# A change to a kernel

A Trainium2 kernel in raw Bass. Each change is traced through the code before it is run; then its result is given, and at the end why.

## The inputs

From the reference program:

~~~python
D_MODEL = 1024
BATCH = 1
SEQ = 512
DEPTH = 1
D_MIX = D_MODEL
D_ATTN = D_MIX // 2
N_ATTN_HEADS = 8
HEAD_DIM = D_ATTN // N_ATTN_HEADS
D_CONV = D_MIX - D_ATTN
CONV_WIDTH = 31
Q_BLOCK = 128
D_IN_PROJ = 3 * D_ATTN + N_ATTN_HEADS + 2 * D_CONV
N_KEYS = 128
N_EXPERTS = N_KEYS * N_KEYS
PEER_HEADS = 8
PEER_QUERY_DIM = 256
PEER_HALF = PEER_QUERY_DIM // 2
PEER_TOPK = 16
PEER_CHUNK = 128
D_PLE = 256
EPS = 1e-6
LN_EPS = 1e-5
kernel_name = "hymba_fox_conformer_peer_layer"
_drawn_inputs = setup_inputs
def setup_inputs(seed: int = 0) -> dict:
    key = jax.random.key(seed)
    ks = jax.random.split(key, 24)
    f32 = jnp.float32
    nrm = lambda k, shape, sc: jax.random.normal(k, shape, f32) * sc
    gain = lambda k, shape: 1.0 + 0.05 * jax.random.normal(k, shape, f32)
    L = DEPTH
    return {
        "x": nrm(ks[0], (BATCH, SEQ, D_MODEL), 1.0),
        "p": nrm(ks[1], (DEPTH, BATCH, SEQ, D_PLE), 1.0),
        "ln_mix": gain(ks[2], (L, D_MODEL)),
        "w_in": nrm(ks[3], (L, D_MODEL, D_IN_PROJ), D_MODEL ** -0.5),
        "b_fgate": 2.0 + 0.5 * jax.random.normal(ks[4], (L, N_ATTN_HEADS), f32),
        "q_norm": gain(ks[5], (L, HEAD_DIM)),
        "k_norm": gain(ks[6], (L, HEAD_DIM)),
        "conv_w": nrm(ks[7], (L, CONV_WIDTH, 1, D_CONV), CONV_WIDTH ** -0.5),
        "conv_b": nrm(ks[8], (L, D_CONV), 0.02),
        "conv_ln_g": gain(ks[9], (L, D_CONV)),
        "conv_ln_b": nrm(ks[10], (L, D_CONV), 0.02),
        "attn_out_norm": gain(ks[11], (L, D_ATTN)),
        "conv_out_norm": gain(ks[12], (L, D_CONV)),
        "w_out": nrm(ks[13], (L, D_MIX, D_MODEL), D_MIX ** -0.5),
        "ln_ffn": gain(ks[14], (L, D_MODEL)),
        "w_peer_q": nrm(ks[15], (L, D_MODEL, PEER_HEADS * PEER_QUERY_DIM), D_MODEL ** -0.5),
        "sub_keys1": nrm(ks[16], (L, N_KEYS, PEER_HALF), PEER_HALF ** -0.5),
        "sub_keys2": nrm(ks[17], (L, N_KEYS, PEER_HALF), PEER_HALF ** -0.5),
        "expert_u": nrm(ks[18], (L, N_EXPERTS, D_MODEL), D_MODEL ** -0.5),
        "expert_v": nrm(ks[19], (L, N_EXPERTS, D_MODEL), PEER_HEADS ** -0.5),
        "ln_pl": gain(ks[20], (L, D_MODEL)),
        "w_pl_gate": nrm(ks[21], (L, D_MODEL, D_MODEL), D_MODEL ** -0.5),
        "w_pl_proj": nrm(ks[22], (L, D_PLE, D_MODEL), D_PLE ** -0.5),
    }
def setup_inputs(seed=0):
    import zlib
    import numpy as np
    out = dict(_drawn_inputs(seed))
    spreads = {}
    factors = {'conv_ln_b': 3.472, 'ln_pl': 8.0}
    for name, (base, spread) in spreads.items():
        noise = np.random.default_rng([zlib.crc32(name.encode()), seed]).standard_normal(out[name].shape)
        drawn = base * np.exp(spread * noise) if base else spread * noise
        out[name] = __import__('jax').numpy.asarray(drawn.astype(out[name].dtype))
    for name, factor in factors.items():
        out[name] = (out[name] * factor).astype(out[name].dtype)
    return out
~~~

## The kernel

This version passes the check below. Parts that the changes do not touch are left out, as marked.

~~~python
from contextlib import ExitStack
import concourse.bass as bass
from concourse import mybir
from concourse.alu_op_type import AluOpType as ALU
F32, F32R, BF16, U32 = mybir.dt.float32, mybir.dt.float32r, mybir.dt.bfloat16, mybir.dt.uint32
ACT = mybir.ActivationFunctionType
AX = mybir.AxisListType
P = 128
D = 1024
S = 512
TT = S // P
KC = D // P
DA = 512
CC = DA // P
H = 8
DH = DA // H
CW = 31
PH = 8
TOP = 16
NK = 128
PLE = 256
EPS, LN_EPS = 1e-6, 1e-5
NEG = -1e38
PROJ = 0
GLU = PROJ + PLE // P
FG = GLU + 2 * CC
QK = FG + 1
VV = QK + 2 * CC
WO = VV + CC
# ... lines 30 to 41 left out
UNITS = P // 8
C_LNMIX, C_LNFFN, C_LNPL, C_YG = 0, KC, 2 * KC, 3 * KC
C_QN = 4 * KC
C_KN = C_QN + 1
C_BF = C_KN + 1
# ... lines 47 to 52 stand in the diff
    ctx = ExitStack()
    with ctx:
        def sb(name, shape, dt=F32):
            return ctx.enter_context(nc.sbuf_tensor(name, shape, dt))
        def sem(name):
            return ctx.enter_context(nc.semaphore(name))
# ... lines 59 to 66 left out
        ident = sb("ident", [P, P])
        iota = sb("iota", [P, P])
        epsc = sb("epsc", [P, 2])
# ... lines 70 to 74 left out
        diag = sb("diag", [P, TT, 2, P])
        xf = sb("xf", [P, 2, S])
        junk = sb("junk", [P, D])
        ps = ctx.enter_context(nc.psum_tensor("ps", [P, 8, S], F32))
        front = ctx.enter_context(ExitStack())
# ... lines 80 to 92 stand in the diff
        bn = fb("bn", [P, TT, 6])
        mv = fb("mv", [P, TT, 2])
        lsd = fb("lsd", [P, TT])
        lrs = fb("lrs", [P, TT])
        with ExitStack() as only_projection:
            def ob(name, shape, dt=F32):
                return only_projection.enter_context(nc.sbuf_tensor(name, shape, dt))
            p_raw = ob("p_raw", [P, PLE // P, S])
            p_hi = ob("p_hi", [P, PLE // P, S], F32R)
            p_lo = ob("p_lo", [P, PLE // P, S], F32R)
        qk = fb("qk", [P, 2 * CC, S])
        with ExitStack() as before_attention:
            def ob(name, shape, dt=F32):
# ... lines 106 to 122 stand in the diff
            return peer.enter_context(nc.sbuf_tensor(name, shape, dt))
        kT = eb("kT", [P, 2, NK])
        qp = eb("qp", [P, 2, S])
        hout = eb("hout", [P, RING, S])
# ... lines 127 to 168 left out
        p_in, col_in, row_in, key_in = (sem(n) for n in ("p_in", "col_in", "row_in", "key_in"))
        x_in = [sem(f"x_in{t}") for t in range(TT)]
        w_in = [sem(f"w_in{i}") for i in range(RING)]
        consts = sem("consts")
        qgain_done = sem("qgain_done")
        hi_done, lo_done = sem("hi_done"), sem("lo_done")
        mm_done = sem("mm_done")
        p_hi_done, p_lo_done = sem("p_hi_done"), sem("p_lo_done")
        pp_act, pp_dve = sem("pp_act"), sem("pp_dve")
        NORMS = ("x", "y", "h1", "h2")
        sq_done = {n: sem("sq_" + n) for n in NORMS}
        ms_done = {n: sem("ms_" + n) for n in NORMS}
        sd_done = {n: sem("sd_" + n) for n in NORMS}
        rs_done = {n: sem("rs_" + n) for n in NORMS}
        diag_done = {n: sem("diag_" + n) for n in NORMS}
        tr_done = {n: sem("tr_" + n) for n in NORMS}
        xf_done = {n: sem("xf_" + n) for n in NORMS}
# ... lines 186 to 200 stand in the diff
        h_stored = [sem(f"h_stored{i}") for i in range(RING)]
        st_done, st_used, rt_a, vd_done, vexp_done, egb_done = (
            sem(n) for n in ("st_done", "st_used", "routing_steps", "vd_done", "vexp_done", "egb_done"))
        egs_done, eg_tr, egT_done, ghi_done, glo_done = (
            sem(n) for n in ("egs_done", "eg_tr", "egT_done", "ghi_done", "glo_done"))
        oh_done, g_mm, g_out = (sem(n) for n in ("oh_done", "g_mm", "g_out"))
        g_stored = [sem("g_stored0"), sem("g_stored1")]
        hq_in, gq_in = [sem("hq_in0"), sem("hq_in1")], [sem("gq_in0"), sem("gq_in1")]
        zero_done, acc_open = sem("zero_done"), sem("acc_open")
        cf_done, chi_done, clo_done = sem("cf_done"), sem("chi_done"), sem("clo_done")
        sg_done, sgp_pre, ov_done = sem("sg_done"), sem("sgp_pre"), sem("ov_done")
        out_done = [sem(f"out_done{i}") for i in range(4)]
# ... lines 213 to 216 left out
        def split_hi(act, s, g=None):
# ... lines 218 to 222 left out
            act.activation(whi[:, slot(s)], raw[:, slot(s)], ACT.Copy).then_inc(hi_done, 1)
        def split_lo(dve, s, g=None):
# ... lines 225 to 227 left out
            dve.tensor_tensor(wlo[:, slot(s)], raw[:, slot(s)], whi[:, slot(s)], ALU.subtract).then_inc(lo_done, 1)
        def u_tile(pe, s, bank, g=None):
# ... lines 230 to 232 left out
            for k in range(KC):
                pe.matmul(ps[:, bank], wl[:, k], ahi[:, k], start=(k == 0), stop=False)
                pe.matmul(ps[:, bank], wh[:, k], alo[:, k], start=False, stop=False)
                last = pe.matmul(ps[:, bank], wh[:, k], ahi[:, k], start=False, stop=(k == KC - 1))
            last.then_inc(mm_done, 1)
        def v_tile(pe, s, a_hi, a_lo, first, final, g=None):
            wait(pe, lo_done, s + 1, g)
            for t in range(TT):
                tok = slice(t * P, (t + 1) * P)
                for n, (a, w) in enumerate(((a_lo, whi), (a_hi, wlo), (a_hi, whi))):
                    for half in range(2):
                        last = pe.matmul(ps[:, 2 * t + half], a[:, tok], w[:, slot(s), half * S:(half + 1) * S],
                                         start=(first and n == 0), stop=(final and n == 2))
            last.then_inc(mm_done, 1)
        def norm_src(name, t, g):
            if name == "y":
                return (att, yc)[g][:, t]
# ... lines 250 to 254 left out
        def norm_act_squares(act, name, t):
            n = NORMS.index(name)
            for g in range(groups(name)):
                act.activation(junk[:, g * width(name):(g + 1) * width(name)], norm_src(name, t, g), ACT.Square,
                               accum_out=ss[:, n, t, g:g + 1]).then_inc(sq_done[name], 1)
        def norm_act_root(act, name, t):
            n, G = NORMS.index(name), groups(name)
            act.wait_ge(ms_done[name], t + 1)
            act.activation(sd[:, n, t, :G], ms[:, n, t, :G], ACT.Sqrt).then_inc(sd_done[name], 1)
        def norm_dve_mean(dve, name, t):
            n, G = NORMS.index(name), groups(name)
            dve.wait_ge(sq_done[name], G * (t + 1))
            dve.tensor_scalar(ms[:, n, t, :G], ss[:, n, t, :G], 1.0 / width(name), EPS, ALU.mult,
                              ALU.add).then_inc(ms_done[name], 1)
        def norm_dve_diag(dve, name, t):
            n, G = NORMS.index(name), groups(name)
            dve.wait_ge(sd_done[name], t + 1)
            dve.reciprocal(rs[:, n, t, :G], sd[:, n, t, :G]).then_inc(rs_done[name], 1)
            dve.wait_ge(rs_done[name], t + 1)
            for g in range(G):
                dve.tensor_scalar(diag[:, t, g], ident[:], rs[:, n, t, g:g + 1], None,
                                  ALU.mult).then_inc(diag_done[name], 1)
        def norm_pe(pe, name, t):
            G = groups(name)
            for b in range(2):
                g = b if G == 2 else 0
                pe.wait_ge(diag_done[name], G * t + g + 1)
                for c in range(4):
                    col = c if G == 2 else 4 * b + c
                    last = pe.matmul(ps[:, 2 * t + b, c * P:(c + 1) * P],
                                     norm_src(name, t, g)[:, col * P:(col + 1) * P], diag[:, t, g],
                                     start=True, stop=True)
                last.then_inc(tr_done[name], 1)
# ... lines 288 to 290 left out
        def norm_dve_gain(dve, name, n):
# ... lines 292 to 296 left out
            dve.tensor_tensor(xf[:, n % 2].rearrange("p (c t) -> p c t", c=4),
                              ps[:, n].rearrange("p (c t) -> p c t", c=4),
                              colc[:, g0:g0 + 4].unsqueeze(2).broadcast_to([P, 4, P]),
                              ALU.mult).then_inc(xf_done[name], 1)
        def norm_act_hi(act, name, n):
            act.wait_ge(xf_done[name], n + 1)
            act.activation(norm_dst(ahi, n // 2, n % 2), xf[:, n % 2].rearrange("p (c t) -> p c t", c=4),
                           ACT.Copy).then_inc(nhi_done[name], 1)
        def norm_dve_lo(dve, name, n):
            dve.wait_ge(nhi_done[name], n + 1)
            dve.tensor_tensor(norm_dst(alo, n // 2, n % 2), xf[:, n % 2].rearrange("p (c t) -> p c t", c=4),
                              norm_dst(ahi, n // 2, n % 2), ALU.subtract).then_inc(nlo_done[name], 1)
        def norm_dve_split(dve, name):
            for n in range(2 * TT + 1):
                if n < 2 * TT:
# ... lines 312 to 317 stand in the diff
                return []
            at = [0, 1, 2][(j - 4) % 3] + 4 * ((j - 4) // 3)
            return [at, at + 1] if (j - 4) % 3 == 2 else [at]
        block = ctx.enter_context(nc.Block())
        @block.sync
        def _(sp):
# ... lines 324 to 335 left out
            sp.dma_start(lnrows[:], rows).then_inc(row_in, 16)
# ... lines 337 to 374 left out
                t, half = n // 2, n % 2
                sp.wait_ge(ov_done, n + 1)
                sp.dma_start(out[t * P:(t + 1) * P, half * S:(half + 1) * S], ov[:, n % 4]).then_inc(out_done[n % 4], 16)
            for i in range(4):
# ... lines 379 to 413 stand in the diff
                               ACT.Copy).then_inc(vt_done, 1)
            act.wait_ge(p_in, 16)
            act.activation(p_hi[:], p_raw[:], ACT.Copy).then_inc(p_hi_done, 1)
            for s in range(2):
# ... lines 418 to 428 left out
            for b in range(4):
                act.activation(pp[:, b // 2, (b % 2) * S:(b % 2 + 1) * S], ps[:, b], ACT.Copy).then_inc(pp_act, 1)
            for s in range(RING, GLU + LEAD):
# ... lines 432 to 435 left out
            act.wait_ge(consts, N_CONSTS)
            for s in range(GLU, WO):
                split_hi(act, s + LEAD)
                if s < FG:
                    if (s - GLU) % 2 == 0:
                        c = (s - GLU) // 2
# ... lines 442 to 444 left out
                        act.activation(sig[:, c % 2], ps[:, 0], ACT.Sigmoid).then_inc(sig_done, 1)
                elif s == FG:
                    act.wait_ge(mm_done, s + 1)
                    act.activation(fz[:, 0], ps[0:H, 0], ACT.Identity,
                                   bias=colc[0:H, C_BF:C_BF + 1]).then_inc(f_act, 1)
                    act.wait_ge(f_act, 1)
                    act.activation(fz[:, 1], fz[:, 0], ACT.Abs).then_inc(f_act, 1)
                    act.wait_ge(f_act, 2)
                    act.activation(fz[:, 2], fz[:, 1], ACT.Exp, scale=-1.0).then_inc(f_act, 1)
                    act.wait_ge(f_act, 3)
                    act.activation(fz[:, 3], fz[:, 2], ACT.Ln, bias=1.0).then_inc(f_act, 1)
                elif s < VV:
                    n = s - QK
                    act.wait_ge(mm_done, s + 1)
# ... lines 459 to 475 stand in the diff
                    act.activation(vT[:, n % 2], ps[:, s % 2], ACT.Copy).then_inc(vT_done, 1)
# ... lines 477 to 499 stand in the diff
                norm_act_squares(act, "y", t)
            for t in range(TT):
                norm_act_root(act, "y", t)
            act.wait_ge(mm_done, WO)
# ... lines 504 to 516 left out
            for s in range(PQ, EU + 1):
                n = s - PQ
                if s < EU:
# ... lines 520 to 523 left out
                    act.activation(qp[:, n % 2], ps[:, s % 2], ACT.Copy).then_inc(u_free, 1)
                if n >= 1:
                    act.wait_ge(sc_mm, n)
                    act.activation(sc[:, :, (n - 1) * NK:n * NK],
                                   ps[:, 2 + (n - 1) % 2].rearrange("p (t k) -> p t k", t=TT),
                                   ACT.Copy).then_inc(sc_done, 1)
# ... lines 530 to 536 left out
            def routing_turn(it, g=None):
                if it >= 1:
                    wait(act, st_used, it, g, 1)
                act.activation(st[:], sc[:, turn(it, g, 1)].rearrange("p (h k) -> p h k", k=NK),
                               ACT.Copy).then_inc(st_done, 1)
# ... lines 542 to 545 left out
                act.activation(vd[:], vd[:], ACT.Exp).then_inc(vexp_done, 1)
# ... lines 547 to 614 left out
            for n in range(2 * TT):
                if n >= 2:
                    act.wait_ge(ov_done, n - 1)
                act.activation(sg[:, n % 2], ps[:, n], ACT.Sigmoid).then_inc(sg_done, 1)
        @block.vector
        def _(dve):
            dve.wait_ge(p_hi_done, 1)
            dve.tensor_tensor(p_lo[:], p_raw[:], p_hi[:], ALU.subtract).then_inc(p_lo_done, 1)
# ... lines 623 to 626 left out
            dve.wait_ge(consts, N_CONSTS)
# ... lines 628 to 634 left out
            for s in range(RING, GLU + LEAD):
                split_lo(dve, s)
            dve.wait_ge(col_in, 16)
            dve.tensor_scalar(qgain[:], colc[:, C_QN:C_QN + 1], DH ** -0.5, None, ALU.mult).then_inc(qgain_done, 1)
            norm_dve_split(dve, "x")
            conv = [0]
            def conv_taps(count, channels):
                for _ in range(count):
                    n = conv[0]
                    if n >= channels * CW:
                        return
                    conv[0] += 1
                    c, w = n // CW, n % CW
                    src = glu[:, c, w:w + S]
                    tap = colc[:, C_CW + c * CW + w:C_CW + c * CW + w + 1]
                    if w == 0:
                        dve.wait_ge(glu_done, c + 1)
                        dve.tensor_scalar(cy[:, c], src, tap, colc[:, C_CB + c:C_CB + c + 1], ALU.mult,
                                          ALU.add).then_inc(conv_done, 1)
                    else:
# ... lines 655 to 670 stand in the diff
                if s < FG and (s - GLU) % 2 == 1:
                    c = (s - GLU) // 2
                    dve.wait_ge(mm_done, s + 1)
                    dve.wait_ge(sig_done, c + 1)
                    dve.tensor_tensor(glu[:, c, CW - 1:], ps[:, 1], sig[:, c % 2], ALU.mult).then_inc(glu_done, 1)
                if s == FG + 1:
                    dve.wait_ge(f_act, 4)
                    dve.scalar_tensor_tensor(fz[:, 1], fz[:, 0], 0.0, fz[:, 3], ALU.min,
                                             ALU.subtract).then_inc(negf_done, 1)
# ... lines 680 to 709 stand in the diff
                    n = (q + 1) * P
# ... lines 711 to 744 stand in the diff
                norm_dve_diag(dve, "y", t)
            norm_dve_split(dve, "y")
            for s in range(WO, WO + KC):
                split_lo(dve, s + LEAD)
            dve.wait_ge(mm_done, WO + KC)
            for t in range(TT):
                dve.tensor_tensor(xs[:, t].rearrange("p (b n) -> p b n", b=2), ps[:, 2 * t:2 * t + 2],
                                  xs[:, t].rearrange("p (b n) -> p b n", b=2), ALU.add).then_inc(h1_done, 1)
# ... lines 753 to 760 left out
            def routing_turn(it, g=None):
                n = [0]
                def step(ins):
                    n[0] += 1
                    ins.then_inc(rt_a, 1)
                    return n[0]
                def need(k):
                    dve.wait_ge(rt_a, k)
                def top16(top_at, idx_at, src, rest):
                    k = [step(dve.max(top_at(r)[:, 0:8], src(r))) for r in range(len(rest))]
                    need(k[-1])
                    k = [step(dve.match_replace(rest[r], top_at(r)[:, 0:8], src(r), NEG)) for r in range(len(rest))]
                    for r in range(len(rest)):
                        step(dve.max_index(idx_at(r)[:, 0:8], top_at(r)[:, 0:8], src(r)))
                    need(k[-1])
                    k = [step(dve.max(top_at(r)[:, 8:16], rest[r])) for r in range(len(rest))]
                    need(k[-1])
                    for r in range(len(rest)):
                        last = step(dve.max_index(idx_at(r)[:, 8:16], top_at(r)[:, 8:16], rest[r]))
                    return last
                def candidates(h0):
                    shape = [P, PH // 2, TOP, TOP]
                    return step(dve.tensor_tensor(
                        cand[:], v16[:, h0:h0 + 4, 0].unsqueeze(3).broadcast_to(shape),
                        v16[:, h0:h0 + 4, 1].unsqueeze(2).broadcast_to(shape), ALU.add))
                def resolve(h0):
                    hs = slice(h0, h0 + 4)
                    shape = [P, PH // 2, TOP, TOP]
                    step(dve.tensor_scalar(ab[:, 0, hs], ic[:, hs], 4, None, ALU.logical_shift_right))
                    k = step(dve.tensor_scalar(ab[:, 1, hs], ic[:, hs], 15, None, ALU.bitwise_and))
                    need(k)
                    k = step(dve.tensor_copy(abf[:, :, hs], ab[:, :, hs]))
# ... lines 793 to 808 left out
                for j in range(STEP):
                    split_lo(dve, EU + it * STEP + j + LEAD, g)
                    if j < PH:
                        last = top16(lambda r: v16[:, j, r], lambda r: i16[:, j, r], lambda r: st[:, 2 * j + r],
# ... lines 813 to 816 left out
                    else:
# ... lines 818 to 822 left out
                        last = top16(lambda r: vs[:, h], lambda r: ic[:, h],
# ... lines 824 to 828 left out
                        if h % 4 == 3:
                            need(last)
                            last = resolve(h - 3)
# ... lines 832 to 844 left out
            def gate_turn(it, g=None):
                for j in range(STEP):
# ... lines 847 to 851 left out
                    for u in units(j):
# ... lines 853 to 855 left out
                        for i in range(8):
# ... lines 857 to 860 left out
                            last = dve.tensor_scalar(oh1l[:, u % 2, i], iota[:], egT[:, 0, t], glo[:, t],
# ... lines 862 to 870 left out
            def coef_make(m, g=None):
# ... lines 872 to 880 left out
                dve.tensor_tensor(cf[:, m % 2].rearrange("p (c t) -> p c t", c=S // CHUNK), a, w,
                                  ALU.mult).then_inc(cf_done, 1)
            def coef_lo(m, g=None):
# ... lines 884 to 886 left out
                dve.tensor_tensor(clo[:, m % 4], cf[:, m % 2], chi[:, m % 4], ALU.subtract).then_inc(clo_done, 1)
# ... lines 888 to 903 left out
            for t in range(TT):
                dve.tensor_tensor(xs[:, t].rearrange("p (b n) -> p b n", b=2), ps[:, 2 * t:2 * t + 2],
                                  xs[:, t].rearrange("p (b n) -> p b n", b=2), ALU.add).then_inc(h2_done, 1)
# ... lines 907 to 913 left out
            for n in range(2 * TT):
                t, half = n // 2, n % 2
                part = slice(half * S, (half + 1) * S)
                dve.wait_ge(sg_done, n + 1)
                dve.tensor_tensor(sg[:, n % 2], sg[:, n % 2], pp[:, t, part], ALU.mult).then_inc(sgp_pre, 1)
# ... lines 919 to 921 left out
                dve.tensor_tensor(ov[:, n % 4], sg[:, n % 2], xs[:, t, part], ALU.add).then_inc(ov_done, 1)
        @block.tensor
        def _(pe):
            pe.wait_ge(p_lo_done, 1)
            for s in range(PROJ, GLU):
                v_tile(pe, s, p_hi[:, s - PROJ], p_lo[:, s - PROJ], s == PROJ, s == GLU - 1)
            pe.wait_ge(pp_act, 4)
            pe.wait_ge(pp_dve, 4)
            for t in range(TT):
                norm_pe(pe, "x", t)
# ... lines 932 to 940 stand in the diff
                    pe.wait_ge(vt_done, n - 1)
                for t in range(TT):
                    last = pe.transpose(ps[:, 4 + n % 2, t * P:(t + 1) * P], vT[:, n % 2, t * P:(t + 1) * P], ident[:])
                last.then_inc(v_tr, 1)
            def bank_wait(s):
                p = s - 2
                if p < GLU:
                    return
                if p < FG:
                    c = (p - GLU) // 2
                    pe.wait_ge(glu_done if (p - GLU) % 2 else sig_done, c + 1)
                elif p == FG:
                    pe.wait_ge(f_act, 1)
                elif p < VV:
                    pe.wait_ge(qkraw_done, p - QK + 1)
                else:
                    pe.wait_ge(vT_done, p - VV + 1)
            for s in range(GLU, WO):
                bank_wait(s)
# ... lines 960 to 967 stand in the diff
                n, rows_h = (q + 1) * P, slice((h % 2) * DH, (h % 2 + 1) * DH)
                bank = ps[:, 2 + i % 2]
                if i >= 2:
# ... lines 971 to 978 stand in the diff
                if i >= 2:
                    pe.wait_ge(pT_done, i - 1)
                for k in range(q + 1):
                    last = pe.transpose(ps[:, 4 + i % 2, k * P:(k + 1) * P], pr[:, i % 3, k * P:(k + 1) * P], ident[:])
                last.then_inc(pT_tr, 1)
# ... lines 984 to 997 stand in the diff
                    att_logits(i)
                if 1 <= i <= len(HEADS):
# ... lines 1000 to 1013 stand in the diff
            for s in range(WO, PQ):
                v_tile(pe, s, ahi[:, s - WO], alo[:, s - WO], s == WO, s == PQ - 1)
            for t in range(TT):
                norm_pe(pe, "h1", t)
            pe.wait_ge(nlo_done["h1"], 2 * TT)
            pe.wait_ge(key_in, 16)
            for s in range(PQ, EU + 1):
# ... lines 1021 to 1025 left out
                if n >= 1:
# ... lines 1027 to 1030 left out
                    for t in range(TT):
                        last = pe.matmul(ps[:, 2 + m % 2, t * NK:(t + 1) * NK], qp[:, m % 2, t * P:(t + 1) * P],
                                         kT[:, m % 2], start=True, stop=True)
                    last.then_inc(sc_mm, 1)
# ... lines 1035 to 1040 left out
            def gate_turn(it, g=None):
                for j in range(STEP):
                    expert_u((TT + it) * STEP + j, g)
                    if j == 1:
# ... lines 1045 to 1047 left out
                        for i in range(3):
                            last = pe.transpose(ps[:, 6, i * P:(i + 1) * P], egs[:, i], ident[:])
                        last.then_inc(eg_tr, 1)
                    for u in units(j):
                        k = UNITS * it + u
                        wait(pe, oh_done, k + 1, g, UNITS)
                        for half in range(2):
# ... lines 1055 to 1057 left out
                            for i in range(4):
                                t = half * 4 + i
                                dst = ps[:, 2 + q % 4, i * NK:(i + 1) * NK]
                                pe.matmul(dst, oh2[:, u % 2, t], oh1h[:, u % 2, t], start=True, stop=False)
                                last = pe.matmul(dst, oh2[:, u % 2, t], oh1l[:, u % 2, t], start=False, stop=True)
# ... lines 1063 to 1142 left out
~~~

## The check

Each version is built for the chip and then run in the instruction-level simulator with its race detector on. The run must end, and the outputs must be finite and agree with the reference within bounds. A version can fail by a data race, a semaphore race, a deadlock, NaN or inf, wrong values, a read of memory that it has not written, or a refusal by the build. The simulator fills memory that was never written with NaN and refuses most reads of bytes that still belong to an earlier tile. The race detector takes semaphore waits and drains, with what follows from them, as order. Queue order serves between TensorE's matmuls and transposes, except in the row-tile case below; on another engine it does not order a compute instruction's write after an earlier compute instruction's read, whatever the distance. It also counts as data races, when nothing orders them, two engines on one PSUM bank and 32-partition quadrant, reads included; two matmuls from different row tiles of one tiling mode into one bank and quadrant; and two Pool instructions in which different Q7 cores both read or both write the same 16 partitions, the cores being counted from each operand's start partition. A wait on an engine's compute instruction covers its earlier compute instructions. Most reads of SBUF or PSUM bytes last written under another tensor's name are refused, padding included.

## Change 1, to the kernel above

~~~diff
--- before.py
+++ after.py
@@ -47,6 +47,7 @@
 C_CB = C_BF + 1
 C_CW = C_CB + CC
 C_END = C_CW + CC * CW
+N_CONSTS = 26
 def slot(s):
     return s % RING
 def hybrid_layer(nc, x, pT, stream, cols, rows, keysT, out, act_dram, gate_dram):
@@ -80,13 +81,18 @@
         def fb(name, shape, dt=F32):
             return front.enter_context(nc.sbuf_tensor(name, shape, dt))
         lnrows = fb("lnrows", [P, 2, DA])
-        negmask = fb("negmask", [P, P])
-        blk = fb("blk", [P, P])
-        sel = fb("sel", [H, H, P])
-        glu = fb("glu", [P, CC, CW - 1 + S])
+        negmask = fb("negmask", [P, P], BF16)
+        identb = fb("identb", [P, P], BF16)
+        blk = fb("blk", [P, 2 * CC, 2 * H])
+        self_ = fb("self_", [P, H, P], BF16)
+        selq = fb("selq", [P, 2 * CC, P], BF16)
+        glu_flat = fb("glu_flat", [P, CC * (CW - 1 + S)])
+        glu = glu_flat[:].rearrange("p (c n) -> p c n", c=CC)
+        yc = glu_flat[:, 0:TT * DA].rearrange("p (t n) -> p t n", t=TT)
         cy = fb("cy", [P, CC, S])
-        vt = fb("vt", [P, TT, DA])
-        negf = fb("negf", [H, S])
+        vt = fb("vt", [P, TT, DA + DH])
+        f3 = fb("f3", [P, S], BF16)
+        r3 = fb("r3", [P, S], BF16)
         nmax = fb("nmax", [P, TT * H])
         den = fb("den", [P, TT * H])
         rden = fb("rden", [P, TT * H])
@@ -106,17 +112,16 @@
                 return before_attention.enter_context(nc.sbuf_tensor(name, shape, dt))
             sig = ob("sig", [P, 2, S])
             sq = ob("sq", [P, 2, S])
-            qkraw = ob("qkraw", [P, 4, S])
-            rt = ob("rt", [P, 2, S])
-            rr = ob("rr", [P, S])
-        fz = qkraw[0:H]
+            rt = ob("rt", [2 * H, S])
+            rr = ob("rr", [2 * H, 2, S])
+            fz = ob("fz", [H, 4, S])
+            negf = ob("negf", [H, 2, S])
+            mid = ob("mid", [2 * H, S], BF16)
         vT = sig
         pr = fb("pr", [P, 3, S])
         pT_sb = fb("pT_sb", [P, 2, S])
         att = fb("att", [P, TT, DA])
-        ct = pr[:, 0:2]
-        csg = pT_sb
-        yc = fb("yc", [P, TT, DA])
+        csg = fb("csg", [P, 2, DA])
         front.close()
         peer = ctx.enter_context(ExitStack())
         def eb(name, shape, dt=F32):
@@ -186,15 +191,17 @@
         nhi_done = {n: sem("nhi_" + n) for n in NORMS}
         nlo_done = {n: sem("nlo_" + n) for n in NORMS}
         sig_done, glu_done, conv_done = sem("sig_done"), sem("glu_done"), sem("conv_done")
-        f_act, negf_done = sem("f_act"), sem("negf_done")
-        sqk_done, qkraw_done, qk_sum, rt_done, rr_done, qk_done = (
-            sem(n) for n in ("sqk_done", "qkraw_done", "qk_sum", "rt_done", "rr_done", "qk_done"))
+        f_act, negf_done, f3_done = sem("f_act"), sem("negf_done"), sem("f3_done")
+        sqk_done, qkraw_done, qk_sum, rt_done, rr_done, r3_done, qk_rms, qk_done = (
+            sem(n) for n in ("sqk_done", "qkraw_done", "qk_sum", "rt_done", "rr_done", "r3_done", "qk_rms",
+                             "qk_done"))
         vT_done, v_tr, vt_done = sem("vT_done"), sem("v_tr"), sem("vt_done")
         logits, max_done, exp_done, pT_tr, pT_done, o_done, rden_done, att_done = (
             sem(n) for n in ("logits", "max_done", "exp_done", "pT_tr", "pT_done", "o_done", "rden_done",
                              "att_done"))
-        cy_tr, ln_dve, lsd_done, ct_done, csg_done, yc_done = (
-            sem(n) for n in ("cy_tr", "ln_dve", "lsd_done", "ct_done", "csg_done", "yc_done"))
+        cy_tr, ln_stat, ln_mean, ln_sub, lsd_done, lrs_done, ln_gain, ln_out, csg_done, yc_done = (
+            sem(n) for n in ("cy_tr", "ln_stat", "ln_mean", "ln_sub", "lsd_done", "lrs_done", "ln_gain", "ln_out",
+                             "csg_done", "yc_done"))
         h1_done, h2_done = sem("h1_done"), sem("h2_done")
         u_free = sem("u_free")
         qp_done, sc_mm, sc_done = sem("qp_done"), sem("sc_mm"), sem("sc_done")
@@ -312,6 +319,7 @@
                     norm_dve_gain(dve, name, n)
                 if n >= 1:
                     norm_dve_lo(dve, name, n - 1)
+        LN_AT = 14
         HEADS = [(q, h) for q in range(TT) for h in range(H)]
         def units(j):
             if j < 4:
@@ -379,35 +387,45 @@
                 sp.wait_ge(out_done[i], 16 * 2 * TT // 4)
         @block.gpsimd
         def _(pool):
-            pool.memset(ident[:], 0.0).then_inc(consts, 1)
-            pool.memset(negmask[:], 0.0).then_inc(consts, 1)
-            pool.memset(sel[:], 0.0).then_inc(consts, 1)
-            pool.memset(blk[:], 0.0).then_inc(consts, 1)
-            pool.wait_ge(consts, 4)
-            pool.affine_select(out=ident[:], in_=ident[:], compare_op=ALU.not_equal, fill=1.0, base=0,
-                               pattern=[[-1, P]], channel_multiplier=1).then_inc(consts, 1)
-            pool.affine_select(out=negmask[:], in_=negmask[:], compare_op=ALU.is_ge, fill=NEG, base=0,
-                               pattern=[[-1, P]], channel_multiplier=1).then_inc(consts, 1)
-            pool.affine_select(out=sel[:], in_=sel[:], compare_op=ALU.not_equal, fill=1.0, base=0,
-                               pattern=[[-1, H], [0, P]], channel_multiplier=1).then_inc(consts, 1)
-            pool.wait_ge(consts, 7)
-            for b in range(2):
-                pool.memset(blk[b * DH:(b + 1) * DH, b * DH:(b + 1) * DH], 1.0).then_inc(consts, 1)
-            pool.wait_ge(consts, 9)
-            pool.iota(iota[:], pattern=[[1, P]], base=0, channel_multiplier=0,
-                      allow_small_or_imprecise_dtypes=True).then_inc(consts, 1)
-            pool.memset(glu[:, :, 0:CW - 1], 0.0).then_inc(consts, 1)
-            pool.memset(epsc[:, 0:1], EPS).then_inc(consts, 1)
-            pool.memset(epsc[:, 1:2], LN_EPS).then_inc(consts, 1)
-        N_CONSTS = 13
+            n = [0]
+            def step(ins):
+                ins.then_inc(consts, 1)
+                n[0] += 1
+                if n[0] < N_CONSTS:
+                    pool.wait_ge(consts, n[0])
+            step(pool.memset(ident[:], 0.0))
+            step(pool.affine_select(out=ident[:], in_=ident[:], compare_op=ALU.not_equal, fill=1.0, base=0,
+                                    pattern=[[-1, P]], channel_multiplier=1))
+            step(pool.memset(epsc[:, 0:1], EPS))
+            step(pool.memset(epsc[:, 1:2], LN_EPS))
+            step(pool.memset(glu[:, :, 0:CW - 1], 0.0))
+            step(pool.memset(blk[:], 0.0))
+            for i in range(2):
+                step(pool.affine_select(out=blk[i * DH:(i + 1) * DH], in_=blk[i * DH:(i + 1) * DH],
+                                        compare_op=ALU.not_equal, fill=1.0, base=-i,
+                                        pattern=[[-2, 2 * CC], [1, 2 * H]], channel_multiplier=0))
+            step(pool.memset(negmask[:], 0.0))
+            step(pool.affine_select(out=negmask[:], in_=negmask[:], compare_op=ALU.is_ge, fill=NEG, base=0,
+                                    pattern=[[-1, P]], channel_multiplier=1))
+            step(pool.tensor_copy(identb[:], ident[:]))
+            step(pool.memset(self_[:], 0.0))
+            step(pool.memset(selq[:], 0.0))
+            step(pool.memset(f3[:], 0.0))
+            step(pool.memset(r3[:], 0.0))
+            step(pool.memset(vt[:, :, DA:], 0.0))
+            for base in (0, 32, 64):
+                step(pool.affine_select(out=self_[base:base + 32], in_=self_[base:base + 32],
+                                        compare_op=ALU.not_equal, fill=1.0, base=0,
+                                        pattern=[[-1, H], [0, P]], channel_multiplier=1))
+                for i in range(2):
+                    part = selq[base:base + 32, :, i * DH:(i + 1) * DH]
+                    step(pool.affine_select(out=part, in_=part, compare_op=ALU.not_equal, fill=1.0, base=-i,
+                                            pattern=[[-2, 2 * CC], [0, DH]], channel_multiplier=1))
+            step(pool.iota(iota[:], pattern=[[1, P]], base=0, channel_multiplier=0,
+                           allow_small_or_imprecise_dtypes=True))
+            assert n[0] == N_CONSTS
         @block.scalar
         def _(act):
-            def qk_root(n):
-                act.wait_ge(qk_sum, n + 1)
-                if n >= 2:
-                    act.wait_ge(rr_done, n - 1)
-                act.activation(rt[:, n % 2], ps[:, 2 + n % 2], ACT.Sqrt, bias=epsc[:, 0:1],
-                               scale=1.0 / DH).then_inc(rt_done, 1)
             def v_copy(n):
                 act.wait_ge(v_tr, n + 1)
                 act.activation(vt[:, :, n * P:(n + 1) * P], ps[:, 4 + n % 2].rearrange("p (t c) -> p t c", t=TT),
@@ -459,17 +477,13 @@
                     if n >= 2:
                         act.wait_ge(qk_sum, n - 1)
                     act.activation(sq[:, n % 2], ps[:, s % 2], ACT.Square).then_inc(sqk_done, 1)
-                    if n == 0:
-                        act.wait_ge(negf_done, 3)
-                    if n >= 4:
-                        act.wait_ge(qk_done, n - 3)
-                    act.activation(qkraw[:, n % 4], ps[:, s % 2], ACT.Copy).then_inc(qkraw_done, 1)
-                    if n >= 1:
-                        qk_root(n - 1)
+                    act.activation(qk[:, n], ps[:, s % 2], ACT.Copy).then_inc(qkraw_done, 1)
                 else:
                     n = s - VV
                     if n == 0:
-                        qk_root(2 * CC - 1)
+                        act.wait_ge(qk_sum, 2 * CC)
+                        act.activation(rt[:], ps[0:2 * H, 2], ACT.Sqrt, bias=epsc[0:2 * H, 0:1],
+                                       scale=1.0 / DH).then_inc(rt_done, 1)
                     act.wait_ge(mm_done, s + 1)
                     if n >= 2:
                         act.wait_ge(v_tr, n - 1)
@@ -477,23 +491,34 @@
                     if n >= 1:
                         v_copy(n - 1)
             v_copy(CC - 1)
-            for i, (q, h) in enumerate(HEADS):
-                n = (q + 1) * P
-                act.wait_ge(max_done, i + 1)
-                if i >= 3:
-                    act.wait_ge(pT_tr, i - 2)
-                act.activation(pr[:, i % 3, :n], ps[:, 2 + i % 2, :n], ACT.Exp, bias=nmax[:, i:i + 1],
-                               accum_out=den[:, i:i + 1]).then_inc(exp_done, 1)
-            for t in range(TT):
-                act.wait_ge(ln_dve, 2 * t + 2)
-                act.activation(lsd[:, t:t + 1], mv[:, t, 1:2], ACT.Sqrt, bias=epsc[:, 1:2]).then_inc(lsd_done, 1)
-            for t in range(TT):
-                act.wait_ge(ct_done, 3 * t + 3)
-                if t >= 2:
-                    act.wait_ge(yc_done, t - 1)
-                act.activation(csg[:, t % 2], ct[:, t % 2], ACT.Sigmoid).then_inc(csg_done, 1)
-            for t in range(TT):
-                act.wait_ge(att_done, t + 1)
+            for i in range(len(HEADS) + 1):
+                if i == LN_AT + 5:
+                    act.wait_ge(ln_mean, TT)
+                    act.activation(lsd[:], mv[:, :, 1], ACT.Sqrt, bias=epsc[:, 1:2]).then_inc(lsd_done, 1)
+                if i == LN_AT + 9:
+                    for t in range(TT):
+                        act.wait_ge(ln_out, t + 1)
+                        if t >= 2:
+                            act.wait_ge(yc_done, t - 1)
+                        act.activation(csg[:, t % 2], yc[:, t], ACT.Sigmoid).then_inc(csg_done, 1)
+                if i < len(HEADS):
+                    q, h = HEADS[i]
+                    n = (q + 1) * P
+                    act.wait_ge(max_done, i + 1)
+                    if i >= 3:
+                        act.wait_ge(pT_tr, i - 2)
+                    act.activation(pr[:, i % 3, :n], ps[:, 2 + i % 2, :n], ACT.Exp, bias=nmax[:, i:i + 1],
+                                   accum_out=den[:, i:i + 1]).then_inc(exp_done, 1)
+                if i >= 1:
+                    q, h = HEADS[i - 1]
+                    n = (q + 1) * P
+                    act.wait_ge(pT_tr, i)
+                    if i >= 3:
+                        act.wait_ge(o_done, i - 2)
+                    act.activation(pT_sb[:, (i - 1) % 2, :n], ps[:, 4 + (i - 1) % 2, :n],
+                                   ACT.Copy).then_inc(pT_done, 1)
+            for t in range(TT):
+                act.wait_ge(att_done, 2 * t + 2)
                 act.wait_ge(yc_done, t + 1)
                 if t >= 1:
                     act.wait_ge(sq_done["y"], 2 * t)
@@ -655,16 +680,22 @@
                         dve.wait_ge(conv_done, n)
                         dve.scalar_tensor_tensor(cy[:, c], src, tap, cy[:, c], ALU.mult,
                                                  ALU.add).then_inc(conv_done, 1)
+            def three_parts(dst, a, rows_n, left, done):
+                dve.tensor_copy(dst[0:rows_n], a).then_inc(done, 1)
+                dve.wait_ge(done, 1)
+                dve.tensor_tensor(left, a, dst[0:rows_n], ALU.subtract).then_inc(done, 1)
+                dve.wait_ge(done, 2)
+                dve.tensor_copy(mid[0:rows_n], left).then_inc(done, 1)
+                dve.wait_ge(done, 3)
+                dve.tensor_copy(dst[32:32 + rows_n], mid[0:rows_n]).then_inc(done, 1)
+                dve.tensor_tensor(left, left, mid[0:rows_n], ALU.subtract).then_inc(done, 1)
+                dve.wait_ge(done, 5)
+                dve.tensor_copy(dst[64:64 + rows_n], left).then_inc(done, 1)
             def qk_norm(n):
-                dve.wait_ge(rt_done, n + 1)
-                if n >= 1:
-                    dve.wait_ge(qk_done, n)
-                dve.reciprocal(rr[:], rt[:, n % 2]).then_inc(rr_done, 1)
-                dve.wait_ge(rr_done, n + 1)
-                dve.wait_ge(qkraw_done, n + 1)
+                dve.wait_ge(qk_rms, n + 1)
                 dve.wait_ge(qgain_done, 1)
                 gain = colc[:, C_KN:C_KN + 1] if n % 2 else qgain[:]
-                dve.scalar_tensor_tensor(qk[:, n], qkraw[:, n % 4], gain, rr[:], ALU.mult,
+                dve.scalar_tensor_tensor(qk[:, n], qk[:, n], gain, ps[:, 2 + n % 2], ALU.mult,
                                          ALU.mult).then_inc(qk_done, 1)
             for s in range(GLU, WO):
                 split_lo(dve, s + LEAD)
@@ -680,30 +711,50 @@
                     dve.wait_ge(negf_done, 1)
                     dve.tensor_scalar(fz[:, 2], fz[:, 1], -1.0, None, ALU.mult).then_inc(negf_done, 1)
                     dve.wait_ge(negf_done, 2)
-                    dve.tensor_tensor_scan(negf[:], fz[:, 2], fz[:, 2], 0.0, ALU.add,
+                    dve.tensor_tensor_scan(negf[:, 0], fz[:, 2], fz[:, 2], 0.0, ALU.add,
                                            ALU.bypass).then_inc(negf_done, 1)
-                if QK < s <= VV:
-                    qk_norm(s - QK - 1)
+                    dve.wait_ge(negf_done, 3)
+                    three_parts(f3, negf[:, 0], H, negf[:, 1], f3_done)
+                if s == VV + 1:
+                    dve.wait_ge(rt_done, 1)
+                    dve.reciprocal(rr[:, 0], rt[:]).then_inc(rr_done, 1)
+                    dve.wait_ge(rr_done, 1)
+                    three_parts(r3, rr[:, 0], 2 * H, rr[:, 1], r3_done)
+                if s == VV + 2:
+                    for n in range(2 * CC):
+                        qk_norm(n)
                 if s > GLU + 1:
-                    conv_taps(7, max(0, min(CC, (s - GLU) // 2)))
-            conv_taps(CC * CW, CC)
-            def pT_copy(i):
-                q, h = HEADS[i]
-                n = (q + 1) * P
-                dve.wait_ge(pT_tr, i + 1)
-                if i >= 2:
-                    dve.wait_ge(o_done, i - 1)
-                dve.tensor_copy(pT_sb[:, i % 2, :n], ps[:, 4 + i % 2, :n]).then_inc(pT_done, 1)
-            def heads_out(q):
-                cols_q = slice(q * H, (q + 1) * H)
-                dve.wait_ge(exp_done, H * (q + 1))
-                dve.reciprocal(rden[:, cols_q], den[:, cols_q]).then_inc(rden_done, 1)
-                dve.wait_ge(rden_done, q + 1)
-                dve.wait_ge(o_done, H * (q + 1))
-                dve.tensor_tensor(att[:, q].rearrange("p (h d) -> p h d", h=H),
-                                  ps[:, 6 + q % 2].rearrange("p (h d) -> p h d", h=H),
-                                  rden[:, cols_q].unsqueeze(2).broadcast_to([P, H, DH]),
+                    conv_taps(4 if s < VV else 2, max(0, min(CC, (s - GLU) // 2)))
+            def heads_out(q, b):
+                k, hs = 2 * q + b, slice(q * H + 4 * b, q * H + 4 * b + 4)
+                dve.wait_ge(exp_done, hs.stop)
+                dve.reciprocal(rden[:, hs], den[:, hs]).then_inc(rden_done, 1)
+                dve.wait_ge(rden_done, k + 1)
+                dve.wait_ge(o_done, hs.stop)
+                dve.tensor_tensor(att[:, q, 4 * b * DH:4 * (b + 1) * DH].rearrange("p (h d) -> p h d", h=4),
+                                  ps[:, 6 + b, 0:4 * DH].rearrange("p (h d) -> p h d", h=4),
+                                  rden[:, hs].unsqueeze(2).broadcast_to([P, 4, DH]),
                                   ALU.mult).then_inc(att_done, 1)
+            def ln_center(t):
+                dve.wait_ge(cy_tr, t + 1)
+                dve.bn_stats(bn[:, t], ps[:, t % 2]).then_inc(ln_stat, 1)
+                dve.wait_ge(ln_stat, t + 1)
+                dve.bn_aggr(mv[:, t], bn[:, t]).then_inc(ln_mean, 1)
+                dve.wait_ge(ln_mean, t + 1)
+                dve.tensor_scalar(yc[:, t], ps[:, t % 2], mv[:, t, 0:1], None, ALU.subtract).then_inc(ln_sub, 1)
+            def ln_scale(t):
+                if t == 0:
+                    dve.wait_ge(lsd_done, 1)
+                    dve.reciprocal(lrs[:], lsd[:]).then_inc(lrs_done, 1)
+                    dve.wait_ge(lrs_done, 1)
+                    dve.wait_ge(row_in, 16)
+                dve.scalar_tensor_tensor(yc[:, t], yc[:, t], lrs[:, t:t + 1], lnrows[:, 0], ALU.mult,
+                                         ALU.mult).then_inc(ln_gain, 1)
+                dve.wait_ge(ln_gain, t + 1)
+                dve.tensor_tensor(yc[:, t], yc[:, t], lnrows[:, 1], ALU.add).then_inc(ln_out, 1)
+            def swish(t):
+                dve.wait_ge(csg_done, t + 1)
+                dve.tensor_tensor(yc[:, t], yc[:, t], csg[:, t % 2], ALU.mult).then_inc(yc_done, 1)
             for i in range(len(HEADS) + 2):
                 if i < len(HEADS):
                     q, h = HEADS[i]
@@ -711,34 +762,16 @@
                     dve.wait_ge(logits, i + 1)
                     dve.tensor_reduce(nmax[:, i:i + 1], ps[:, 2 + i % 2, :n], AX.X, ALU.max,
                                       negate=True).then_inc(max_done, 1)
-                if 1 <= i <= len(HEADS):
-                    pT_copy(i - 1)
-                if i >= 2 and (i - 2) % H == H - 1:
-                    heads_out((i - 2) // H)
-            for t in range(TT):
-                dve.wait_ge(cy_tr, t + 1)
-                dve.bn_stats(bn[:, t], ps[:, t]).then_inc(ln_dve, 1)
-                dve.wait_ge(ln_dve, 2 * t + 1)
-                dve.bn_aggr(mv[:, t], bn[:, t]).then_inc(ln_dve, 1)
-            for t in range(TT):
-                dve.wait_ge(lsd_done, t + 1)
-                dve.reciprocal(lrs[:, t:t + 1], lsd[:, t:t + 1]).then_inc(ln_dve, 1)
-            dve.wait_ge(row_in, 16)
-            for t in range(TT + 1):
-                if t < TT:
-                    dve.wait_ge(ln_dve, 2 * TT + t + 1)
-                    if t >= 2:
-                        dve.wait_ge(yc_done, t - 1)
-                    dve.tensor_scalar(ct[:, t % 2], ps[:, t], mv[:, t, 0:1], lrs[:, t:t + 1], ALU.subtract,
-                                      ALU.mult).then_inc(ct_done, 1)
-                    dve.wait_ge(ct_done, 3 * t + 1)
-                    dve.tensor_tensor(ct[:, t % 2], ct[:, t % 2], lnrows[:, 0], ALU.mult).then_inc(ct_done, 1)
-                    dve.wait_ge(ct_done, 3 * t + 2)
-                    dve.tensor_tensor(ct[:, t % 2], ct[:, t % 2], lnrows[:, 1], ALU.add).then_inc(ct_done, 1)
-                if t >= 1:
-                    dve.wait_ge(csg_done, t)
-                    dve.tensor_tensor(yc[:, t - 1], ct[:, (t - 1) % 2], csg[:, (t - 1) % 2],
-                                      ALU.mult).then_inc(yc_done, 1)
+                if i >= 2 and (i - 2) % 4 == 3:
+                    heads_out((i - 2) // H, (i - 2) // 4 % 2)
+                if i < LN_AT:
+                    conv_taps(CC * CW if i == LN_AT - 1 else 3, CC)
+                elif i < LN_AT + TT:
+                    ln_center(i - LN_AT)
+                elif LN_AT + 5 <= i < LN_AT + 5 + TT:
+                    ln_scale(i - LN_AT - 5)
+                elif LN_AT + 10 <= i < LN_AT + 10 + TT:
+                    swish(i - LN_AT - 10)
             for t in range(TT):
                 norm_dve_mean(dve, "y", t)
             for t in range(TT):
@@ -932,9 +965,15 @@
             pe.wait_ge(nlo_done["x"], 2 * TT)
             def qk_squares(n):
                 pe.wait_ge(sqk_done, n + 1)
+                pe.matmul(ps[0:2 * H, 2], blk[:, n], sq[:, n % 2], start=(n == 0),
+                          stop=(n == 2 * CC - 1)).then_inc(qk_sum, 1)
+            def qk_spread(n):
+                pe.wait_ge(r3_done, 6)
+                if n == 0:
+                    pe.wait_ge(rt_done, 1)
                 if n >= 2:
-                    pe.wait_ge(rt_done, n - 1)
-                pe.matmul(ps[:, 2 + n % 2], blk[:], sq[:, n % 2], start=True, stop=True).then_inc(qk_sum, 1)
+                    pe.wait_ge(qk_done, n - 1)
+                pe.matmul(ps[:, 2 + n % 2], selq[:, n], r3[:], start=True, stop=True).then_inc(qk_rms, 1)
             def v_transpose(n):
                 pe.wait_ge(vT_done, n + 1)
                 if n >= 2:
@@ -960,8 +999,13 @@
                 u_tile(pe, s, s % 2)
                 if QK < s <= VV:
                     qk_squares(s - QK - 1)
+                if s == VV + 2:
+                    for n in range(2):
+                        qk_spread(n)
                 if s > VV:
                     v_transpose(s - VV - 1)
+            for n in range(2, 2 * CC):
+                qk_spread(n)
             v_transpose(CC - 1)
             def att_logits(i):
                 q, h = HEADS[i]
@@ -971,8 +1015,8 @@
                     pe.wait_ge(exp_done, i - 1)
                 pe.matmul(bank[:, :n], qk[rows_h, 2 * (h // 2), q * P:(q + 1) * P], qk[rows_h, 2 * (h // 2) + 1, :n],
                           start=True, stop=False)
-                pe.matmul(bank[:, :n], sel[:, h], negf[:, :n], start=False, stop=False)
-                pe.matmul(bank[:, n - P:n], ident[:], negmask[:], start=False, stop=True).then_inc(logits, 1)
+                pe.matmul(bank[:, :n], self_[:, h], f3[:, :n], start=False, stop=False)
+                pe.matmul(bank[:, n - P:n], identb[:], negmask[:], start=False, stop=True).then_inc(logits, 1)
             def att_transpose(i):
                 q, h = HEADS[i]
                 pe.wait_ge(exp_done, i + 1)
@@ -984,14 +1028,15 @@
             def att_values(i):
                 q, h = HEADS[i]
                 pe.wait_ge(pT_done, i + 1)
-                if q >= 2 and h == 0:
-                    pe.wait_ge(att_done, q - 1)
+                if q >= 1 and h % 4 == 0:
+                    pe.wait_ge(att_done, 2 * q - 1 + h // 4)
                 for k in range(q + 1):
-                    last = pe.matmul(ps[:, 6 + q % 2, h * DH:(h + 1) * DH], pT_sb[:, i % 2, k * P:(k + 1) * P],
-                                     vt[:, k, h * DH:(h + 1) * DH], start=(k == 0), stop=(k == q))
+                    last = pe.matmul(ps[:, 6 + h // 4, h % 4 * DH:(h % 4 + 2) * DH],
+                                     pT_sb[:, i % 2, k * P:(k + 1) * P], vt[:, k, h * DH:(h + 2) * DH],
+                                     start=(k == 0), stop=(k == q))
                 last.then_inc(o_done, 1)
             pe.wait_ge(qk_done, 2 * CC)
-            pe.wait_ge(negf_done, 3)
+            pe.wait_ge(f3_done, 6)
             pe.wait_ge(vt_done, CC)
             for i in range(len(HEADS) + 2):
                 if i < len(HEADS):
@@ -1000,14 +1045,15 @@
                     att_transpose(i - 1)
                 if i >= 2:
                     att_values(i - 2)
-            pe.wait_ge(conv_done, CC * CW)
-            pe.wait_ge(exp_done, len(HEADS))
-            for t in range(TT):
-                for c in range(CC):
-                    last = pe.transpose(ps[:, t, c * P:(c + 1) * P], cy[:, c, t * P:(t + 1) * P], ident[:])
-                last.then_inc(cy_tr, 1)
-            pe.wait_ge(ct_done, 3 * TT)
-            pe.wait_ge(att_done, TT)
+                if LN_AT <= i < LN_AT + TT:
+                    t = i - LN_AT
+                    pe.wait_ge(conv_done, CC * CW)
+                    if t >= 2:
+                        pe.wait_ge(ln_sub, t - 1)
+                    for c in range(CC):
+                        last = pe.transpose(ps[:, t % 2, c * P:(c + 1) * P], cy[:, c, t * P:(t + 1) * P], ident[:])
+                    last.then_inc(cy_tr, 1)
+            pe.wait_ge(att_done, 2 * TT)
             for t in range(TT):
                 norm_pe(pe, "y", t)
             pe.wait_ge(nlo_done["y"], 2 * TT)
~~~

### Trace

1. Hunks in order.
- `N_CONSTS = 26` moves to module level.
- Buffers: bf16 `negmask`, `identb`, `self_`, `selq`, `f3`, `r3`; `blk` [P,8,16]; `yc` becomes a view of `glu_flat`; `vt` gains 64 columns.
- In `before_attention`: `rt`, `rr`, `fz`, `negf`, `mid`; `qkraw` goes; `csg` gets its own buffer.
- New semaphores: `f3_done`, `r3_done`, `qk_rms`, `lrs_done`, and an `ln_*` family. `LN_AT = 14`.
- Pool: a serial chain of constants.
- ACT: raw q/k copied into `qk`; one Sqrt from bank 2; the `pT_sb` copy, `lsd` and `csg` move into the heads loop.
- DVE: `three_parts`, in-place `qk_norm`, `heads_out(q, b)`, layernorm steps and the conv tail inside the heads loop.
- PE: `qk_squares` accumulates into `ps[0:16, 2]`; `qk_spread` on banks 2/3; bf16 bias matmuls; 128-wide `att_values` on banks 6/7; `cy` transposes on banks 0/1.

2. Pool count: 2+2+1+1+2+2+1+4+1 = 16, plus 3×3 = 9, plus iota = 26, which matches. Each step waits for the previous one, so the Q7 cores are ordered. ACT and DVE wait on `consts`, and PE reads `blk` behind `sqk_done`. Fills start at partitions 0, 32, 64. `NEG` fits bf16.

3. Reused bytes. `pr`, `pT_sb`, `att`, `csg` are allocated after `before_attention` closes. Per partition: `sig` 0–4K, `sq` 4–8K, `rt` 8–10K, `rr` 10–14K, `fz` 14–22K, `negf` 22–26K, `mid` 26–27K. Over them: `pr` 0–6K, `pT_sb` 6–10K, `att` 10–18K, `csg` 18–22K. Is each old use finished before the new write? `pr` slots 0,1 cover `vT`: the Exp follows `max_done`, then `logits`, after PE's `wait_ge(vt_done, CC)`, hence after all V transposes. `sq` readers precede `logits` on PE. `rt`, `rr`, `fz` were last read by DVE before `qk_done` 8 and `f3_done` 6, both waited on by PE before the logits. `qk` over `p_raw`/`p_hi`/`p_lo`: the ACT write follows `mm_done`, after PE's `pp_dve` wait. All ordered.

4. Bank 2 before attention. The eight `qk_squares` matmuls form one group, `start` at n=0; `u_tile` uses banks 0/1, so nothing clears its bits. The Sqrt waits `qk_sum` 8. `qk_spread(0)` waits `rt_done` 1 and `r3_done` 6; n≥2 waits `qk_done` n−1, the DVE reader of that bank. Banks 0/1 of `u_tile` keep `bank_wait` on `qkraw_done`, which covers the earlier Square.

5. Values. `blk[p, n, j]` is 1 where −i −2n + j = 0, so row 2n+i holds head i of tile n. `selq` is 1 where p − 2n − i = 0 within each 32-block, summing the three parts; other rows are zero against zeroed `r3`. This takes the channel index from the operand's start partition, as the author evidently intends; the Trainium skill does not say. `self_` selects row h likewise.

6. `three_parts`. Two-input ops both start at partition 0. Op 5 rewrites `left` after op 3 read it: `wait_ge(done, 3)` orders that. `mid` rewritten in the `r3` call after the `f3` reads: does anything order it? The waits on `rr_done` 1 and `done` 2 name later DVE instructions and cover the earlier ones. `done` 5 waits on the last of two same-engine increments. Copies to partitions 32 and 64 have one input and start on a quadrant boundary.

7. In-place `qk_norm`: ACT's writes of `qk[:, n]` precede its Sqrt, whose `rt_done` DVE waited on at s=VV+1. One PSUM tensor input only.

8. Deadlock before attention? DVE at s=VV+2 runs `qk_norm` 0..7, needing `qk_spread(2..7)`, issued after `u_tile(VV+3)`. That needs `lo_done` for tile VV+3, made at DVE trip VV+3−LEAD, which is ≤ VV+2 and first in its trip when LEAD ≥ 1. `split_lo(VV+2+LEAD)` needs the ring slot of tile VV+2+LEAD−RING, an earlier tile. `bank_wait(VV+3)` needs `vT_done` 2 from ACT trip VV+1. ACT trip VV+3 splits tile VV+3+LEAD; lines 218–227 are left out. `v_transpose(3)` follows the spreads, which need only DVE. No cycle in the printed lines.

9. Conv count. s runs 2..22 with GLU=2, FG=10, VV=19. Trips 4..18 give 4 each = 60, never limited by channels (8 ≤ 31, 16 ≤ 62); trips 19..22 give 8: 68. The heads loop adds 3×13 = 39, and i=13 finishes to 124.

10. `yc` over `glu`. `ln_center(0)` writes after `cy_tr` 1, which follows `conv_done` 124, covering every `glu` read. All 2048 columns are written under the same tensor name. Banks 0/1: t≥2 waits `ln_sub` t−1; earlier ACT reads of `vT` sources are covered by `vt_done` 4.

11. Loop cycles. PE trip 14 waits `conv_done` 124, finished at DVE trip 13, needing `logits` 14 and `o_done` ≤ 12, already issued. PE trip 16 waits `ln_sub` 1 from DVE trip 14. ACT trip 19 waits `ln_mean` 4 (DVE trip 17). ACT trip 23 waits `ln_out` 1..4 (DVE trips 19..22, needing logits ≤ 22), and for t=2 `yc_done` 1, for t=3 `yc_done` 2.

12. Can those be met? `swish(0)` is in DVE trip 24, `swish(1)` in trip 25. DVE trip 24 first waits `logits` 25, that is `att_logits(24)`. In PE, `att_logits(24)` waits `exp_done` 23 (heads 0..22, done by ACT trip 22). But PE trip 23 comes before: `att_logits(23)`, `att_transpose(22)` (`exp_done` 23, `pT_done` 21), `att_values(21)` (`pT_done` 22). `pT_done` 22 is the copy of head 21, at ACT trip 22: available. So `att_logits(24)` issues, DVE trip 24 reduces; (24−2)%4 = 2, no `heads_out`; `swish(0)` runs, `yc_done` 1, and ACT passes t=2.

13. t=3 needs `yc_done` 2, from DVE trip 25. That trip first waits `logits` 26, that is `att_logits(25)` in PE trip 25, which waits `exp_done` 24, the Exp of head 23. That Exp sits in ACT trip 23 after the csg loop, where ACT is blocked on `yc_done` 2. PE is stopped even earlier, at `att_transpose(23)` in trip 24, on the same `exp_done` 24. DVE trip 25 also runs `heads_out` with k=23, waiting `exp_done` 24. ACT waits on DVE, DVE on PE, PE on ACT: a cycle on every schedule.

14. Remaining places, up to the stall. `att_values` h=0 writes columns 0:128 of bank 6, h=1 restarts at 64:192 with `start` at k=0; each head's first 64 columns stay final, h%4=3 ends at 320 ≤ 512, and h=7 reads the zeroed pad 512:576. The wait `att_done` 2q−1+h//4 names `heads_out(q−1, b)`, count 2(q−1)+b+1: equal. `pT_sb` copy of head i−1 waits `o_done` i−2, the reader of head i−3 in that slot. `ln_scale(0)` after `ln_sub` writes: `lrs_done` covers them. `norm_pe` "y" is never reached.

15. No race or unwritten read was found ahead of ACT trip 23; the SBUF total cannot be formed from the printed lines, leaving a small chance of a build refusal. The cycle of step 13 is certain, so the forecast is a deadlock.

Verdict before the run: it deadlocks (chance of passing: 2 in 100).

### Result

The version deadlocked.

~~~text
DeadlockException: Deadlock detected!
simulate(): machine quiescent with 8 timeline(s) still parked — deadlock:
  Core 0: ACT waits for DVE, DVE waits for PE, PE waits for ACT.
  The program has branches, so an instruction said to be still to come may never run.
  Core 0: ACT is stuck at I-985 (Activation, kernel.py:503): yc_done (Sem191) is 1 and must be >= 2. DVE I-3453 (TensorTensor, kernel.py:757) would add 1, but comes 4 instructions after I-3446, where DVE is stuck; 2 more instructions would add to it.
  Core 0: DVE is stuck at I-3446 (TensorReduce, kernel.py:763): logits (Sem174) is 25 and must be >= 26. PE I-6669 (Matmult, kernel.py:1019) would add 1, but comes 9 instructions after I-6658, where PE is stuck; 6 more instructions would add to it.
  Core 0: PE is stuck at I-6658 (EventSemaphore, just before kernel.py:1026): exp_done (Sem176) is 23 and must be >= 24. ACT I-988 (Activation, kernel.py:510) would add 1, but comes 3 instructions after I-985, where ACT is stuck; 8 more instructions would add to it.
  Core 0: SP is stuck at I-110 (DMACopy, kernel.py:349): nlo_y (Sem154) is 0 and must be >= 8. DVE I-3513 (TensorTensor, kernel.py:314) would add 1, but comes 37 instructions after I-3446, where DVE is stuck; 7 more instructions would add to it.
  Core 0: PL is stuck at I-11277 (EventSemaphore, just after kernel.py:424): barrier_Pool_Activation_PE_DVE_SP_gather (Sem96) is 0 and must be >= 4. ACT I-11268 (Drain, just after kernel.py:643) would add 1, but comes 10
~~~

## Trying a fix

Step 13 found this fault. ACT at kernel.py:503 holds yc_done 1 and needs 2, DVE holds logits 25 and needs 26, and PE holds exp_done 23 and needs 24. The repair must release Exp 23 before Sigmoid 3, so each Sigmoid gets its own trip.

~~~diff
--- before.py
+++ after.py
@@ -496,10 +496,10 @@
                     act.wait_ge(ln_mean, TT)
                     act.activation(lsd[:], mv[:, :, 1], ACT.Sqrt, bias=epsc[:, 1:2]).then_inc(lsd_done, 1)
-                if i == LN_AT + 9:
-                    for t in range(TT):
-                        act.wait_ge(ln_out, t + 1)
-                        if t >= 2:
-                            act.wait_ge(yc_done, t - 1)
-                        act.activation(csg[:, t % 2], yc[:, t], ACT.Sigmoid).then_inc(csg_done, 1)
+                if LN_AT + 9 <= i < LN_AT + 9 + TT:
+                    t = i - LN_AT - 9
+                    act.wait_ge(ln_out, t + 1)
+                    if t >= 2:
+                        act.wait_ge(yc_done, t - 1)
+                    act.activation(csg[:, t % 2], yc[:, t], ACT.Sigmoid).then_inc(csg_done, 1)
                 if i < len(HEADS):
                     q, h = HEADS[i]
~~~

Sigmoids 0 to 3 run in ACT trips 23 to 26. The last two wait for the swishes of DVE trips 24 and 25, which need exp_done no higher than 25 and o_done 24, all fed by ACT trips up to 24. Waits and counts stay unchanged. The remaining risk is a fault first reached in norm "y", or in left-out lines where the expert buffers reuse the shifted front layout. Chance of passing: 85 in 100.

The patched version passed the check.

The run confirms the cure, and its counts follow from the printed code; nothing was run on a chip. No wait is added, though Sigmoid 1 now stands behind Exp 23, which it did not need. The cause's "must release Exp 23 before Sigmoid 3" is false: a `csg` slot for each t would drop the `yc_done` wait, SBUF space permitting. The patch gives up the unbroken block of four Sigmoids, which now alternate with Exps. The forecast's remark about left-out lines was a guess.

## Why change 1 failed

The rule comes from the code and the message: an increment queued behind a blocked wait on its engine cannot arrive until that wait is met. The same `yc_done` wait stood in the passing kernel, but after the heads loop, when every Exp had been issued and no `logits` wait remained.

A chip would hang too (not run): the Trainium skill, Debugging Trainium Hangs, names unsatisfiable semaphore waits as a cause of hangs.

The trace in hindsight. Step 13 decided it, prepared by step 12.

Step 13's "`heads_out` with k=23" is false: the call is `heads_out(2, 1)`, so k = 5; its `exp_done` 24 is right. Step 11's "needing logits ≤ 22" is false: DVE trip 22 waits for `logits` 23.

Step 8 rested on left-out lines, step 3 on an assumed allocation layout, and step 5 on a guessed channel index. The first result settles step 15's space doubt and step 8's possible earlier cycle. The patched version keeps step 5's lines and passed, which settles that guess for the simulator only. It also ran past step 14's last point, norm "y", and no second fault was named.

To carry over. When work moves into a pipelined loop shared by several engines, take each of its waits, slot-reuse waits included, and find the trip that makes its increment. Check that the waits ahead of that increment do not need, directly or through another engine, an instruction queued behind the wait being checked.
